# A change to a kernel

A Trainium2 kernel in Tile. Each change is traced through the code before it is run; then its result is given, and at the end why.

## The inputs

From the reference program:

~~~python
D_MODEL = 1024
BATCH = 1
SEQ = 256
DEPTH = 2
N_MIXERS = 2
N_LRU = (DEPTH + 1) // 2
N_FOX = DEPTH // 2
D_RNN = D_MODEL
LRU_BLOCKS = 16
LRU_BLOCK_DIM = D_RNN // LRU_BLOCKS
CONV_WIDTH = 4
LRU_C = 8.0
N_HEADS = 16
HEAD_DIM = D_MODEL // N_HEADS
Q_BLOCK = 128
D_FF = 4 * D_MODEL
EPS = 1e-6
NEG_INF = -1e30
DEPTH_2 = 1
SB_WIDTH = D_MODEL // 2
SB_HEAD_DIM = 64
SB_HEADS = SB_WIDTH // SB_HEAD_DIM
SB_BLOCK = 128
HGRN_WIDTH = D_MODEL // 2
HGRN_HEAD_DIM = 128
HGRN_HEADS = HGRN_WIDTH // HGRN_HEAD_DIM
HGRN_CHUNK = 64
N_EXPERTS = 32
TOP_K = 4
D_FF_2 = D_MODEL
SWIGLU_ALPHA = 1.702
SWIGLU_LIMIT = 7.0
EXPERT_BLOCK = 128
DEEPNORM_ALPHA = (2 * DEPTH_2) ** 0.25
DEEPNORM_BETA = (8 * DEPTH_2) ** -0.25
LN_EPS = 1e-5
RMS_EPS = 1e-6
IN_SPLITS = (SB_WIDTH, SB_WIDTH, SB_WIDTH, HGRN_WIDTH, HGRN_WIDTH, HGRN_WIDTH, HGRN_WIDTH, D_MODEL, D_MODEL)
IN_WIDTH = sum(IN_SPLITS)
_drawn_inputs = setup_inputs
def setup_inputs(seed=0):
    out = dict(first_inputs(seed))
    for name, value in second_inputs(seed + 1).items():
        if name != "x":
            out[name + "_2"] = value
    return out
def setup_inputs(seed=0):
    import zlib
    import numpy as np
    out = dict(_drawn_inputs(seed))
    spreads = {}
    factors = {'mix_norm': 3.349,
     'lru_b_r': 3.881,
     'lru_b_i': 2.952,
     'fox_q_gain': 8.0,
     'fox_k_gain': 7.45,
     'hgrn_lb_logits_2': 28.173,
     'hgrn_norm_g_2': 29.556,
     'router_b_2': 16.643,
     'expert_b_up_2': 26.175,
     'expert_b_down_2': 8.0,
     'ln2_b_2': 2.738}
    for name, (base, spread) in spreads.items():
        noise = np.random.default_rng([zlib.crc32(name.encode()), seed]).standard_normal(out[name].shape)
        drawn = base * np.exp(spread * noise) if base else spread * noise
        out[name] = __import__('jax').numpy.asarray(drawn.astype(out[name].dtype))
    for name, factor in factors.items():
        out[name] = (out[name] * factor).astype(out[name].dtype)
    return out
~~~

## The kernel

This version passes the check below. Parts that the changes do not touch are left out, as marked.

~~~python
from contextlib import ExitStack
import numpy as np
import concourse.bass as bass
import concourse.tile as tile
from concourse import mybir
from concourse._compat import with_exitstack
F32 = mybir.dt.float32
F32R = mybir.dt.float32r
BF = mybir.dt.bfloat16
I32 = mybir.dt.int32
U32 = mybir.dt.uint32
U8 = mybir.dt.uint8
# ... lines 13 to 17 left out
D = 1024
KT = 8
S = 256
DFF = 4096
NE = 32
EPS = 1e-6
LN_EPS = 1e-5
ALPHA = 2.0 ** 0.25
NEG = -1e30
LEVELS = [128, 64, 32, 16, 8, 4, 2, 1]
SLOTS = 64
NA, NF, NG = 5, 4, 2
TAKEN = 118
WIDE = {12: 2}
MIX_ORDER = [2048, 1536, 3072, 0, 512, 1024, 3584, 4096, 4608, 2560, 5120]
def rank_of_position():
    rest = iter(range(2 + len(WIDE), NE))
    return [0, 1] + [WIDE[p] if p in WIDE else next(rest) for p in range(2, NE)]
def phases():
    out, left = [], None
    for p in range(NE):
        if p in WIDE and left is not None:
            out.append(("D", left))
            left = None
        out.append(("U", p))
        if left is not None:
            out.append(("D", left))
        left = p
        if p in WIDE:
            out.append(("D", p))
            left = None
    return out + [("D", left)]
PHASES = phases()
# ... lines 51 to 55 left out
def vector_rows(i):
    rows = {
        "mix_norm": i["mix_norm"], "conv_w": i["lru_conv_w"], "conv_b": i["lru_conv_b"], "b_r": i["lru_b_r"],
        "b_i": i["lru_b_i"], "lam": i["lru_lambda"], "mlp_norm": i["mlp_norm"], "norm_g": i["hgrn_norm_g_2"],
        "ln1_gp": in_pairs(i["ln1_g_2"]), "ln1_bp": in_pairs(i["ln1_b_2"]),
        "lb": i["hgrn_lb_logits_2"], "ln1_g": i["ln1_g_2"], "ln1_b": i["ln1_b_2"],
        "q_gain": np.tile(i["fox_q_gain"], 2), "k_gain": np.tile(i["fox_k_gain"], 2),
    }
    rows = {n: np.asarray(a).reshape(-1, 128) for n, a in rows.items()}
    n = 0
    for name, a in rows.items():
        VROWS[name] = n
        n += a.shape[0]
    return np.concatenate(list(rows.values()))
# ... lines 70 to 73 left out
def shape_constants():
# ... lines 75 to 82 left out
    f["slots"] = np.broadcast_to(1 + np.arange(128), (128, 128))
# ... lines 84 to 95 left out
    f["first"] = block & (i[:, None] % NE == 0)
# ... lines 97 to 112 left out
    return {"cf": np.ascontiguousarray(cf), "cb": bfc, "um": um, "fx": fox.astype(np.float32), "ident": np.eye(128, dtype=np.float32)}
shape_constants()
@with_exitstack
def fused(ctx: ExitStack, tc: tile.TileContext, d, out, dbg=None):
# ... lines 117 to 122 left out
    consts = ctx.enter_context(tc.tile_pool(name="consts", bufs=1))
# ... lines 124 to 127 left out
    class Part:
        def __init__(self, k, n):
            self.ap = area[:, k * 2048:(k + n) * 2048]
        def tile(self, shape, dtype, tag=None, name=None):
            assert shape == [128, self.ap.shape[1]] and dtype == F32
            return self.ap
    parts_A = [Part(0, 2), Part(3, 2), Part(2, 1)]
    singles_A = [Part(k, 1) for k in range(4)]
    def mm(name="mm"):
        return ps.tile([128, 512], F32, tag="mm", name=name)
    def acc(name="acc"):
        return pa.tile([128, 1024], F32, tag="acc", name=name)
    x = xpool.tile([128, 2, D], F32, name="x")
    xf = x.rearrange("p a (k t) -> p (a k) t", t=S)
    ident = consts.tile([128, 128], F32, name="ident")
# ... lines 143 to 145 left out
    ncd = CF["slots"][0]
# ... lines 147 to 151 left out
    def C(name, rows=128):
        o, w = CF[name]
        return cd[:rows, o:o + w] if o < ncd else cf[:rows, o - ncd:o - ncd + w]
# ... lines 155 to 172 left out
    def small_consts(cp):
        pool.dma_start(bf_row, d["fox_b_f"].to_broadcast([128, 16]))
# ... lines 175 to 183 left out
    def log_sigmoid(pl, z, rows, n, tag, aside=False):
        t = [pl.tile([128, n], F32, tag=f"{tag}{i}", name=f"{tag}{i}", bufs=1)[:rows] for i in range(4)]
# ... lines 186 to 218 left out
    def rsqrt(pl, v, shape, tag, bufs=2):
        y = pl.tile(shape, F32, tag=tag + "y", name=tag + "y", bufs=bufs)
        t = pl.tile(shape, F32, tag=tag + "t", name=tag + "t", bufs=bufs)
# ... lines 222 to 227 left out
    def norm_chain(pl, st, mv, tag, bias=True):
        q = pl.tile([128, 5], F32, name=f"{tag}q", bufs=1)
# ... lines 230 to 256 left out
                if next(g, gens) is gens:
                    gens.remove(g)
    def split(dst_h, dst_l, src):
        act.copy(dst_h, src)
# ... lines 261 to 267 stand in the diff
    def load_chunk(pl, key, e, j):
        two = pl in paired
        r = pl.tile([128, 4096 if two else 2048], F32, tag="raw", name="raw")
        if j < KT:
            ap = rows_by(w_up[e, j // 2 * 256:j // 2 * 256 + 256, :], e, 2)
            parts = [(0, ap if two else ap[:, j % 2:j % 2 + 1])]
        else:
# ... lines 275 to 277 left out
            if key == NE - 1 and m == 1:
                ap = parts[0][1]
                n = 4 if two else 2
                parts = [(k * D, ap[:, k:k + 1]) for k in range(n)] if not two else \
                    [(0, ap[:, 0:2])] + [(k * D, ap[:, k:k + 1]) for k in (2, 3)]
# ... lines 283 to 285 left out
        for k in range(2 if two else 1):
            chunk_of[key, j + k] = r[:, k * 2048:(k + 1) * 2048]
        return 2 if two else 1
    def fill(*first_ones):
        for i, pl in first_ones:
            pos, j = ORDER[i]
            load_chunk(pl, pos, pos, j)
# ... lines 293 to 299 stand in the diff
            if j == 0 and pos >= 2:
                e = sp.value_load(ids[0:1, pos:pos + 1], min_val=0, max_val=NE - 1)
                expert_of[pos] = ds(e, 1)
            stream["next"] += load_chunk(pl, pos, pos if pos < 2 else expert_of[pos], j)
# ... lines 304 to 336 left out
    def split_to(h):
        while state["split"] <= min(h, 2 * len(plan) - 1):
# ... lines 339 to 350 left out
            for q in (slice(0, 512), slice(512, 1024)) if i == 0 else (slice(0, 1024),):
                copy, sub = [e[n % len(e)] for e in state["share"]]
                if copy == "d":
                    dve.tensor_copy(wh[:, q], src[:, q])
                else:
                    act.copy(wh[:, q], src[:, q])
                lows.append((i, pool if sub == "p" else dve, wl[:, q], src[:, q], wh[:, q].bitcast(F32)))
# ... lines 358 to 378 left out
    def cols_of(w, c0):
        return [(w[r:r + 512, c0:c0 + 512].rearrange("(k p) c -> p k c", p=128), 4) for r in range(0, D, 512)]
    def rows_of(w, r0, rows):
        return [(w[r:r + 256, :].rearrange("(k p) c -> p k c", p=128), 2) for r in range(r0, r0 + rows, 256)]
# ... lines 383 to 388 left out
    def row_weights(w, r0, rows):
        return Weights(rows_of(w, r0, rows))
    def make_plan():
        w = d["lru_w_in"][0]
        for c0 in (D, D + 512, 0, 512):
            plan.extend(cols_of(w, c0))
        n = len(plan)
        plan.extend(rows_of(d["lru_w_out"][0], 0, D))
        whole.extend(range(n, len(plan)))
        for layer in range(2):
            w1, w2 = d["mlp_w1"][layer], d["mlp_w2"][layer]
            plan.extend(cols_of(w1, 0))
            for g in range(8):
                if g < 7:
                    plan.extend(cols_of(w1, (g + 1) * 512))
                plan.extend(rows_of(w2, g * 512, 512))
            if layer == 0:
                w = d["fox_w_in"][0]
                for g in range(6):
                    if g < 4:
                        for j in range(3):
                            plan.extend(quarter_of(w, j * D + g * 256))
                    if g >= 2:
                        plan.extend(rows_of(d["fox_w_out"][0], 256 * (g - 2), 256))
        for c0 in MIX_ORDER:
            plan.extend(cols_of(d["w_in_2"][0], c0))
        for n in ("w_branch_sb_2", "w_branch_hgrn_2"):
            for g in range(2):
                plan.extend(branch_of(d[n][0], g))
        plan.extend(rows_of(d["w_out_2"][0], 0, D))
    make_plan()
    def three(out_ap, lh, ll, rh, rl, first, last):
        pe.matmul(out_ap, lh, rh, start=first, stop=False, skip_group_check=True)
# ... lines 422 to 452 left out
    def accum(a, w, aH, aL, steps, first):
        for n, (i, k) in enumerate(steps):
            wh, wl = w[i]
            for f in range(KT):
                s = slice(f * 128, (f + 1) * 128)
                three(a[f // 2][:, f % 2], wh[:, s], wl[:, s], aH[:, k, :], aL[:, k, :],
                      first and n == 0 and f % 2 == 0, False)
    def last_banks(a, w, aH, aL, steps, fresh=False):
        split_to(w.half(steps[-1][0]) + 2)
        def bank(b):
            for n, (i, k) in enumerate(steps):
                wh, wl = w.held(i)
                for f in (2 * b, 2 * b + 1):
                    s = slice(f * 128, (f + 1) * 128)
# ... lines 467 to 470 left out
    def operand(bank, scale_col, at=4, rows=True):
        hH = hpool.tile([128, KT, S], F32R, tag="hH", name="hH")
        hL = hpool.tile([128, KT, S], F32R, tag="hL", name="hL")
        if scale_col is not None:
            sums = mp.tile([128, 2, S], F32, name="sums", bufs=1)
        def high(b):
            two = slice(2 * b, 2 * b + 2)
            if scale_col is None:
                act.copy(hH[:, two], xf[:, two])
# ... lines 480 to 482 left out
        def low(b):
            two = slice(2 * b, 2 * b + 2)
# ... lines 485 to 490 left out
        def square(b):
            if scale_col is None:
                return
            sq = sums if b == 0 else mp.tile([128, 2, S], F32, name="sq", bufs=2)
# ... lines 495 to 499 left out
            if b == 3:
                pool.tensor_add(sums[:, 0], sums[:, 0], sums[:, 1])
                dve.tensor_add(sq[:, 0], sq[:, 0], sq[:, 1])
                dve.tensor_add(sums[:, 0], sums[:, 0], sq[:, 0])
            elif b:
                (dve if bank is None and b == 2 else pool).tensor_add(sums, sums, sq)
# ... lines 506 to 528 left out
        def scales():
            p = mm("pss")
            for t in range(2):
                pe.matmul(p[:, t:t + 1], sums[:, 0, t * 128:(t + 1) * 128], ones[:, 0:1],
                          start=(t == 0), stop=True, skip_group_check=True)
            run(norm_scale(p[:, 0:2], rs, rows))
        state["pending"].append((at, scales))
        return hH, hL, rs
    def norm_scale(ss, rs, rows):
# ... lines 538 to 541 left out
        rs.append(y)
        col = [slice(t, t + 1) for t in range(2)]
        dve.tensor_scalar(v, ss, 1.0 / D, EPS, op0=OP.mult, op1=OP.add)
# ... lines 545 to 555 left out
        if rows:
            dg = npool.tile([128, 2, 128], F32, name="dg", tag="junk", bufs=1)
            rs.append(dg)
            for t in range(2):
                dve.tensor_scalar_mul(dg[:, t], ident, y[:, t:t + 1])
# ... lines 561 to 576 left out
    mp = mlp_pool.enter_context(tc.tile_pool(name="mlp", bufs=2, reuse_waits="tile"))
    with tc.tile_pool(name="lru", bufs=1) as lp:
# ... lines 579 to 616 left out
        def gates(g):
# ... lines 618 to 647 left out
        def root(g):
# ... lines 649 to 741 left out
    def mlp(layer, h, scale_col, at=4, rows=True, middle={}):
        hH, hL, rs = h
        NG = DFF // 512
# ... lines 745 to 1022 left out
    with ExitStack() as mixo, ExitStack() as attn:
        mo_ = mixo.enter_context(tc.tile_pool(name="mixo", bufs=1, reuse_waits="tile"))
        mp = attn.enter_context(tc.tile_pool(name="mix", bufs=1, reuse_waits="tile"))
# ... lines 1026 to 1029 left out
        gates = [mo_.tile([128, KT, S], F32, name=f"gate{i}") for i in range(2)]
        hix = ExitStack()
        hip = hix.enter_context(tc.tile_pool(name="hgrnv", bufs=1, reuse_waits="tile"))
# ... lines 1033 to 1035 left out
        cmp_ = cmx.enter_context(tc.tile_pool(name="sums", bufs=1, reuse_waits="tile"))
# ... lines 1037 to 1040 left out
        hi = hip.tile([128, 2, 512], F32, name="hi")
# ... lines 1042 to 1089 left out
        def halves(ap, m):
            return ap.rearrange("p h (b m) -> p (h b) m", m=m).rearrange("p (n two) m -> p n two m", two=2)
        def prepare(li):
# ... lines 1093 to 1102 left out
            cv, zv, qv, kv = (halves(q, m) for q in (cum, zz, hq, hk))
# ... lines 1104 to 1106 left out
            else:
                dve.tensor_sub(cv[:, :, 0], cv[:, :, 0, m - 1:m].to_broadcast([128, 4 * nb, m]), cv[:, :, 0])
# ... lines 1109 to 1112 left out
        def level(li):
            zz = zzs.pop(li)
            if li == 0:
# ... lines 1116 to 1119 left out
                act.copy(scT[:, :, 2, :], p)
            else:
                for t in range(2):
# ... lines 1123 to 1126 left out
                    dve.copy_predicated(scT[:, :, t], um[:, li - 1][:, None, :].to_broadcast([128, 4, 128]), p)
        def diagonal():
            for t in range(2):
# ... lines 1130 to 1133 left out
                dve.copy_predicated(scT[:, :, t], um[:, 7][:, None, :].to_broadcast([128, 4, 128]), p)
        hs = {}
        def hgrn_out():
            ms = mp.tile([128, 8], F32, name="oms")
            po = [mm("pHO").rearrange("p (h e) -> p h e", h=4) for _ in range(2)]
            for t in range(2):
                for hd in range(4):
                    vs = hi[:, :, hd * 128:(hd + 1) * 128]
# ... lines 1142 to 1153 left out
        def hgrn_norm():
# ... lines 1155 to 1158 left out
            for t in range(2):
                on = scT[:, :, t]
                dve.tensor_mul(on, po[t], rr[:, 4 * t:4 * t + 4, None].to_broadcast([128, 4, 128]))
                hs["on"].append(on)
        def hgrn_turn():
            for t in range(2):
                p = mm("pHT").rearrange("p (h t) -> p h t", h=4)
                for hd in range(4):
                    pe.transpose(p[:, hd], hs["on"][t][:, hd], ident)
                s = slice(t * 128, (t + 1) * 128)
# ... lines 1169 to 1171 left out
        def sb_logits(pr):
# ... lines 1173 to 1184 left out
            for q, s in ((pz[0], slice(0, 4)), (pz[1][:, 0:2], slice(4, 6))):
                dve.scalar_tensor_tensor(u[:, s], q, 0.0, u[:, s], op0=OP.max, op1=OP.add)
            pool.tensor_mul(u[:, 0:4], u[:, 0:4], C("before")[:, None, :].to_broadcast([128, 4, 128]))
            act.copy(sh, u)
# ... lines 1189 to 1218 left out
        act.copy(kT, p)
        p = tmj(1024, [lambda: level(1), None, lambda: prepare(3)])
        act.copy(sv, p)
        sb_logits(0)
        for s in range(4):
            hooks = [None, lambda s=s: level(2 + s), lambda s=s: (sb_sums(s), prepare(4 + s))]
            if s < 3:
                i, g = divmod(s, 2)
                p = fm(3584 + s * 512, hooks)
                (act.copy if g else dve.tensor_copy)(gates[i][:, 4 * g:4 * g + 4], p)
            else:
                p = tmj(2560, hooks)
                act.copy(hi, p)
            sb_values(s)
            if s < 3:
                sb_logits(s + 1)
        sbx.close()
# ... lines 1236 to 1242 stand in the diff
        second = ctx.enter_context(tc.tile_pool(name="second", bufs=NG // 2, side="right", reuse_waits="tile"))
# ... lines 1244 to 1250 stand in the diff
        hgrn_out()
        hix.close()
        mH = hpool.tile([128, KT, S], F32R, tag="hH", name="mH")
        mL = hpool.tile([128, KT, S], F32R, tag="hL", name="mL")
        def branch(i, g, wn, hooks=None):
            s = slice(4 * g, 4 * g + 4)
# ... lines 1257 to 1259 left out
            dve.tensor_mul(gates[i][:, s], gates[i][:, s], p)
            if i == 1:
                dve.tensor_add(gates[1][:, s], gates[0][:, s], gates[1][:, s])
                split(mH[:, s], mL[:, s], gates[1][:, s])
        state["share"] = ("a", "dp")
        branch(0, 0, "w_branch_sb_2", [hgrn_norm])
        hgrn_turn()
        branch(0, 1, "w_branch_sb_2")
# ... lines 1268 to 1274 stand in the diff
        sp.dma_start(rwr, d["router_w_2"][0].rearrange("(k p) e -> p k e", p=128))
        rbr = npool.tile([128, NE], F32, name="rbr", tag="rs")
        sp.dma_start(rbr, d["router_b_2"].to_broadcast([128, NE]))
        branch(1, 0, "w_branch_hgrn_2")
        state["share"] = ("a", "d")
        branch(1, 1, "w_branch_hgrn_2")
        mixo.close()
# ... lines 1282 to 1288 stand in the diff
        for g in range(4):
            sp.dma_start(bias[32 * g:32 * g + 32], d["expert_b_up_2"][0][:, g % 2 * D:g % 2 * D + D])
        route_b = mo.tile([128, 2, 128], BF, name="route_b")
        upto_b, ones_b = route_b[:, 0], route_b[:, 1]
# ... lines 1293 to 1295 left out
        dve.tensor_scalar_mul(ident_a, ident, ALPHA)
# ... lines 1297 to 1299 left out
        def router_weights():
            for n, name in enumerate(("ln1_g", "ln1_b")):
                col = V[:, VROWS[name]:VROWS[name] + KT, None].to_broadcast([128, KT, NE])
# ... lines 1303 to 1306 left out
        def router_centre(rsum):
# ... lines 1308 to 1310 left out
            dve.scalar_tensor_tensor(rwc, p[:, 0:1].to_broadcast([128, KT, NE]), -1.0 / D, rw2[:, 0],
# ... lines 1312 to 1317 left out
        def steps_of(w, steps, t, c, first=False, last=False):
            s = slice(c * 512, (c + 1) * 512)
            for n, (i, k) in enumerate(steps):
                wh, wl = w.held(i)
                three(a[t, c], mH[:, k, t * 128:(t + 1) * 128], mL[:, k, t * 128:(t + 1) * 128],
                      wh[:, s], wl[:, s], first and n == 0, last and n == len(steps) - 1)
        def out_proj(w, steps, first=False):
            for i, k in steps:
                w[i]
                for t in range(2):
                    for c in range(2):
                        steps_of(w, [(i, k)], t, c, first and k == 0)
        out_proj(w, [(i, i) for i in range(4)], True)
        w = row_weights(d["w_out_2"][0], 512, 512)
        out_proj(w, [(0, 4), (1, 5)])
        wp2x.close()
        rawE = ctx.enter_context(tc.tile_pool(name="rawE", bufs=1, side="right", reuse_waits="tile"))
        paired.append(rawE)
# ... lines 1336 to 1342 stand in the diff
            for k in range(KT):
                pe.matmul(a[t, k // 4][:, k % 4 * 128:k % 4 * 128 + 128], xf[:, k, t * 128:(t + 1) * 128], ident_a,
                          start=False, stop=False, skip_group_check=True)
# ... lines 1346 to 1352 left out
        xs = [n3f[:, t * D:t * D + D].rearrange("p (k t) -> p k t", k=KT) for t in range(2)]
        st = mo.tile([128, 2, 2, 6], F32, name="st")
        mv = mo.tile([128, 2, 2], F32, name="mv")
        M4 = mo.tile([128, 2, 4, NE], BF, name="M4")
        M = M4[:, :, 0]
        lg = mo.tile([128, 2, NE], F32, name="lg")
        m8 = mo.tile([128, 2, 8], F32, name="m8")
        RG = mo.tile([128, 2, 2, NE], F32, name="RG")
        rn, nm, norms = {}, {}, {}
        def residual(t, c):
            steps_of(w, [(2, 6), (3, 7)], t, c, last=True)
            def add():
                if t and c:
                    dve.bn_stats(st[:, t, c], a[t, c])
                act.copy(x[:, t, c * 512:(c + 1) * 512], a[t, c])
# ... lines 1368 to 1370 left out
        def cross(t, c):
            p = acc("pT")[:, :512]
            for k in range(4):
                pe.transpose(p[:, k * 128:(k + 1) * 128], x[:, t, (4 * c + k) * 128:(4 * c + k + 1) * 128], ident)
            act.copy(xs[t][:, 4 * c:4 * c + 4], p.rearrange("p (k t) -> p k t", k=4))
# ... lines 1376 to 1385 left out
        def chosen():
# ... lines 1387 to 1389 left out
            dve.tensor_tensor(oh, C("experts")[:, None, None, :].to_broadcast([128, 2, 4, NE]),
                              top[:, :, 8:12, None].to_broadcast([128, 2, 4, NE]), op=OP.is_equal)
            with nc.allow_low_precision("zeros and ones"):
                dve.tensor_reduce(M, oh.rearrange("p t j e -> p t e j"), AX.X, OP.add)
        def spread(P, rc, s0):
            dve.tensor_tensor(P, C("slots")[:, None, s0:s0 + SLOTS].to_broadcast([128, 2, SLOTS]),
                              rc.to_broadcast([128, 2, SLOTS]), op=OP.is_equal)
# ... lines 1397 to 1410 left out
        paired.append(rawC)
        fill((14, rawC))
        first_sel = hpool.tile([128, 2, SLOTS], F32R, tag="hH", name="first_sel")
        pls[0], pls[1] = mm("pl"), mm("pl")
# ... lines 1415 to 1424 left out
        act.copy(first_sel, C("first")[:, :, None].to_broadcast([128, 2, SLOTS]))
        for t in range(2):
            for c in range(2):
                h = slice(c * 512, (c + 1) * 512)
# ... lines 1429 to 1434 left out
        early_hps = [[bank("hp") for _ in range(2)]]
        first_bias(early_hps, first_sel.rearrange("p b s -> p (b s)"))
        warm = mm("warm")
# ... lines 1438 to 1444 stand in the diff
        pe.matmul(pr[:, 1], upto_b, M[:, 1], start=False, stop=True, skip_group_check=True)
        keep_warm(2)
# ... lines 1447 to 1458 stand in the diff
    Q = ml.tile([128, 2, NE], F32R, name="Q")
    cnt = ml.tile([128, 1], F32, name="cnt")
    ids = ml.tile([1, NE], I32, name="ids")
    lst = ml.tile([1, 2, 16], I32, name="ovlst")
    novi = ml.tile([1, 1], I32, name="novi")
    wk = ctx.enter_context(tc.tile_pool(name="moewk", bufs=2, reuse_waits="tile"))
    gcol, bcol = [V[:, VROWS[n]:VROWS[n] + KT, None].to_broadcast([128, KT, SLOTS]) for n in ("ln1_gp", "ln1_bp")]
    def first_gather(P, xT, of):
        xp = x.rearrange("t a (m p j) -> t a m j p", m=4, j=2)
        for s in of:
            p = mm("pX").rearrange("p (k s) -> p k s", k=KT)
            for k in range(s.start, s.stop):
                for t in range(2):
                    pe.matmul(p[:, k], xp[:, t, k // 2, k % 2], P[:, t], start=(k == s.start and t == 0),
                              stop=(k == s.stop - 1 and t == 1), skip_group_check=True)
            if s.stop == 2:
                for k in range(2):
                    act.activation(xT[:, k], p[:, k], AF.Identity, scale=vc("ln1_gp", k), bias=vc("ln1_bp", k))
                continue
# ... lines 1478 to 1491 stand in the diff
        for i, t in ((0, 0), (1, 0), (0, 1), (1, 1), (2, 0), (2, 1)):
            for k in range(KT):
                pe.matmul(p[:, k], n3p[:, i, t, k // 2, k % 2], P[:, t],
                          start=(i + k + t == 0), stop=(i == 2 and t == 1), skip_group_check=True)
        for s in (slice(0, 4), slice(4, 8)):
            dve.tensor_mul(xT[:, s], p[:, s], gcol[:, s])
            dve.tensor_add(xT[:, s], xT[:, s], bcol[:, s])
    def gate_slots(P, gc):
        G = wk.tile([128, 2, 2, SLOTS], F32, name="G", bufs=1)
        for t in range(2):
            dve.tensor_scalar_mul(G[:, t], P[:, t, None, :].to_broadcast([128, 2, SLOTS]), gc[:, t])
        return G
    def turned_gates(G, PT, psum=mm):
        p = psum("pG")
        for t in range(2):
            pe.transpose(p[:, t * 128:(t + 1) * 128], G[:, t].rearrange("p a s -> p (a s)"), ident)
        gcol = wk.tile([128, 1], F32, name="gcol", bufs=4)
        dve.tensor_reduce(gcol, p[:, :S], AX.X, OP.add)
        dve.tensor_scalar(PT, p[:, :S], 0.0, None, op0=OP.is_gt)
        return gcol
    def first_layer(hps, xTs, sel, chunks, release):
        if sel is not None:
            first_bias(hps, sel)
        for k in range(KT):
            w = chunks(k)
            for hp, xT in zip(hps, xTs):
                for b in range(2):
                    for g in range(2):
                        c0 = g * D + b * 512
                        pe.matmul(hp[b][64 * g:64 * g + 64], xT[:, k],
                                  w[:, c0:c0 + 512], start=False, stop=(k == KT - 1), skip_group_check=True)
            release(k)
    def gated(hp, second=False):
        hv = [p.rearrange("p (j two) -> p j two", two=2) for p in hp]
        xall = wk.tile([128, 2, 256], F32, name="xl", bufs=1)
        xl = [xall[:, b] for b in range(2)]
        both = wk.tile([128, 2, 256], F32, name="sgm2", tag="xT") if second else \
            wk.tile([128, 2, 256], F32, name="sgm", bufs=1)
        sgm = [both[:, b] for b in range(2)]
        def gate(b):
            dve.tensor_scalar_min(sgm[b], hv[b][:, :, 0], 7.0)
            act.activation(sgm[b], sgm[b], AF.Sigmoid, scale=1.702)
        def clip(b):
            dve.tensor_scalar(xl[b], hv[b][:, :, 1], 7.0, -7.0, op0=OP.min, op1=OP.max)
        def gated_x(b):
            dve.scalar_tensor_tensor(sgm[b], hv[b][:, :, 0], 7.0, sgm[b], op0=OP.min, op1=OP.mult)
        def product(b):
            dve.scalar_tensor_tensor(xl[b], xl[b], 1.0, sgm[b], op0=OP.add, op1=OP.mult)
# ... lines 1540 to 1548 left out
    def turned(xl, psum=mm, tag="sgm"):
        p = psum("paT").rearrange("p (i t) -> p i t", i=4)
        rows = xl.rearrange("t b j -> t (b j)").rearrange("t (p i) -> t i p", i=4)
        aT = wk.tile([128, 4, 128], F32, name="aT", tag="xT") if tag == "xT" else \
            wk.tile([128, 4, 128], F32, name="aT", tag="sgm", bufs=1)
        for i in range(4):
            pe.transpose(p[:, i], rows[:, i], ident)
        for i in (0, 2):
            act.copy(aT[:, i:i + 2], p[:, i:i + 2])
        return aT
    def second_layer(aT, chunks, release, banks=None, behind=None):
# ... lines 1560 to 1562 left out
        py = [b() if callable(b) else b for b in banks]
        for q in range(4):
            w = chunks(KT + q)
            for i in range(2):
# ... lines 1567 to 1570 left out
                for c in range(2):
                    pe.matmul(py[c], aT[:, j, g * 64:(g + 1) * 64],
                              w[:, i * D + c * 512:i * D + c * 512 + 512], start=(kt == 0), stop=(kt == KT - 1),
# ... lines 1574 to 1577 left out
    def keep(py, gcol, y=None):
        y = wk.tile([128, D], F32R, name="y", bufs=1) if y is None else y
        for c in range(2):
            s, h = slice(c * 512, (c + 1) * 512), slice(64 * c, 64 * c + 64)
# ... lines 1582 to 1585 left out
    def combine(y, PT):
        for t in range(2):
            for c in range(2):
                s = slice(c * 512, (c + 1) * 512)
                p = mm("pC")
# ... lines 1591 to 1597 stand in the diff
        for t in range(2):
            pe.matmul(pc[:, 1, 0:1], M4[:, t].rearrange("p a e -> p (a e)"), ones_b[:, 0:1],
                      start=False, stop=(t == 1), skip_group_check=True)
        krow = wk.tile([128, NE], F32, name="krow", bufs=1)
        dve.scalar_tensor_tensor(krow, pc[:, 0], 32.0, C("tie"), op0=OP.mult, op1=OP.add)
        dve.tensor_copy(cnt, pc[:, 1, 0:1])
        kcol = wk.tile([128, 1], F32, name="kcol", bufs=1)
        dve.scalar_tensor_tensor(kcol, cnt, 32.0, C("tiecol"), op0=OP.mult, op1=OP.add)
        rk = wk.tile([128, 1], F32, name="rk", bufs=1)
        tmp32 = wk.tile([128, NE], F32, name="tmp32", bufs=1)
        dve.tensor_scalar(tmp32, krow, kcol, 0.0, op0=OP.is_gt, op1=OP.add, accum_out=rk)
        rk2 = wk.tile([128, 2], F32, name="rk2", bufs=1)
        dve.scalar_tensor_tensor(rk2, rk.to_broadcast([128, 2]), 1.0, C("block"), op0=OP.add, op1=OP.mult)
        dve.tensor_tensor(Q, C("ranks")[:, None, :].to_broadcast([128, 2, NE]),
                          rk2[:, :, None].to_broadcast([128, 2, NE]), op=OP.is_equal)
    def number_experts():
        pid = mm("pid")
        pe.matmul(pid[:1, :NE], C("idcol", 32), Q[:32, 0].bitcast(F32), start=True, stop=True)
        dve.tensor_copy(ids, pid[:1, :NE])
    def by_token():
        prg = mm("prg")
        for n in range(2):
            for t in range(2):
                pe.transpose(prg[:32, n * 256 + t * 128:n * 256 + (t + 1) * 128], RG[:, n, t], ident)
        act.copy(RGT[:32], prg[:32].rearrange("p (n t) -> p n t", n=2))
    def by_position():
        prp = mm("prp").rearrange("p (n t e) -> p n t e", n=8, t=2)
        for n in range(2):
            for t in range(2):
                pe.matmul(prp[:, n, t], RGT[:32, n, t * 128:(t + 1) * 128], Q[:32, 0].bitcast(F32), start=(n + t == 0), stop=True,
                          skip_group_check=True)
        dve.tensor_copy(RP, prp[:, 0:2])
    def gates_of_tokens():
        gs = wk.tile([128, 2], F32, name="gs", bufs=1)
        gn = wk.tile([128, 2], F32, name="gn", bufs=1)
# ... lines 1633 to 1636 left out
        dve.tensor_mul(lg, lg, M)
        dve.tensor_reduce(gs, lg, AX.X, OP.add)
        dve.reciprocal(gs, gs)
        for t in range(2):
            dve.tensor_scalar_mul(RG[:, 1, t], lg[:, t], gs[:, t:t + 1])
    def residual_sum():
        for c in range(2):
            s = slice(c * 512, (c + 1) * 512)
            gain = mm("pg")
            for k in range(4):
                pe.matmul(gain[:, k * 128:(k + 1) * 128], vc("ln1_g", 4 * c + k).to_broadcast([128, 128]), ident,
# ... lines 1648 to 1658 stand in the diff
        cum = wk.tile([1, 2 * NE], F32, name="ovcum", bufs=1)
        both = wk.tile([1, 2, 16, 2 * NE], BF, name="ovboth", tag="y", bufs=1)
        eq, es = both[:, 0], both[:, 1]
        pcp = mm("pcp")
        for h in range(2):
            s = slice(h * NE, (h + 1) * NE)
            pe.matmul(pcp[:1, s], cnt[:32], Q[:32, 0].bitcast(F32), start=(h == 0), stop=True, skip_group_check=True)
        dve.tensor_tensor(ov, pcp[:1, :2 * NE], C("caps", 1), op=OP.is_gt)
        dve.tensor_tensor_scan(cum, ones[:1, 0:1].to_broadcast([1, 2 * NE]), ov, 0.0, op0=OP.mult, op1=OP.add)
        dve.tensor_copy(novi, cum[:, 2 * NE - 1:])
        dve.tensor_tensor(eq, cum[:, None, :].to_broadcast([1, 16, 2 * NE]),
                          C("sixteen", 1)[:, :, None].to_broadcast([1, 16, 2 * NE]), op=OP.is_equal)
        dve.tensor_mul(eq, eq, ov[:, None, :].to_broadcast([1, 16, 2 * NE]))
        lstf = wk.tile([1, 16], F32, name="lstf", bufs=1)
        for n, name in enumerate(("pairs", "places")):
            dve.tensor_mul(es, eq, C(name, 1)[:, None, :].to_broadcast([1, 16, 2 * NE]))
# ... lines 1675 to 1678 left out
    for pos in range(NE):
        us_of[pos] = [(no + j, j) for j in range(2 if pos in WIDE else 1)]
        no += len(us_of[pos])
    ready = {}
    def columns(pos):
        src = RG if pos < 2 else RP
        return src[:, 0, :, pos:pos + 1], src[:, 1, :, pos:pos + 1]
    def spread_units(pos):
        for no, j in us_of[pos]:
            ready[no] = {"P": wk.tile([128, 2, SLOTS], BF, name="P")}
            spread(ready[no]["P"], columns(pos)[0], j * SLOTS)
    def spread_gates(no, pos):
        ready[no]["G"] = gate_slots(ready[no]["P"], columns(pos)[1])
    def gather_units(pos):
        for no, _ in us_of[pos]:
            ready[no]["xT"] = wk.tile([128, KT, SLOTS], F32, name="xT")
            gather(ready[no]["P"], ready[no]["xT"])
# ... lines 1696 to 1722 stand in the diff
        sel = wk.tile([128, 2, SLOTS], F32R, name="sel", tag="xl", bufs=1)
        dve.tensor_copy(sel, q.bitcast(F32).to_broadcast([128, 2, SLOTS]))
        return sel.rearrange("p g s -> p (g s)")
    hps_of, aT_of, xl_of = {}, {}, {}
    def select_next(n):
        if n + 1 < len(PHASES) and PHASES[n + 1][0] == "U":
            p = PHASES[n + 1][1]
            sels.append(select(Q[:, :, p:p + 1]))
    def handed_back(pos, j):
        load_to(NUMBER[pos, j] + 1 + len(slots))
        for f in later.get((pos, j), ()):
            f()
    def first_of(n, pos):
        units = us_of[pos]
        go_on = PHASES[n + 1] if PHASES[n + 1] == ("D", pos - 1) else None
        def release(j):
            handed_back(pos, j)
            if j == 0 and go_on:
# ... lines 1741 to 1747 stand in the diff
                if pos + 1 < NE:
                    spread_units(pos + 1)
        hps_of[pos] = [[bank("hp") for _ in range(2)] for _ in units] if pos else early_hps
        first_layer(hps_of[pos], [ready[no]["xT"] for no, _ in units], sels.pop() if pos else None,
                    lambda j: chunk_of.pop((pos, j)), release)
        if pos in WIDE:
            xl_of[pos] = gated(hps_of[pos][0])
        for k, (no, _) in enumerate(units):
            if k:
                spread_gates(no, pos)
# ... lines 1758 to 1764 stand in the diff
        def kept(j):
            if j not in held:
                held[j] = chunk_of.pop((pos, j))
            return held[j]
        def release(j):
            handed_back(pos, j)
        if pos not in aT_of:
# ... lines 1772 to 1774 left out
        if len(units) == 1:
            select_next(n)
        for k, (no, _) in enumerate(units):
# ... lines 1778 to 1782 left out
            if more:
                aT_of[pos] = turned(xl_of.pop(pos))
                select_next(n)
            if waiting:
                combine(*waiting.pop())
            waiting.append((keep(py, ready[no]["g"]), ready[no]["PT"]))
            del ready[no]
    ln2 = []
    def gains():
        ln2.append(second.tile([128, 4, D], F32, tag="raw", name="ln2"))
        for n in range(2):
            sp.dma_start(ln2[0][:, n], d["ln2"][n:n + 1].to_broadcast([128, D]))
    later[NE - 3, 10] = [gains]
    fin, rs = {}, {}
    def sums(parts):
        for t, c in parts:
            fin[t, c] = mm("fin")
            pe.matmul(fin[t, c], ident, x[:, t, c * 512:(c + 1) * 512], start=True, stop=False)
    halves_of = [slice(0, 512), slice(512, 1024)]
    def last_norm(y, PT, root):
        u = area[:, :2 * D].rearrange("p (t c) -> p t c", t=2)
        q = wk.tile([128, 16], F32, name="lnq", bufs=1)
        st = wk.tile([128, 2, 2, 6], F32, name="lnst", bufs=1)
        gain, bias = ln2[0][:, 0], ln2[0][:, 1]
        mv = q[:, 0:4].rearrange("p (t n) -> p t n", n=2)
# ... lines 1808 to 1814 stand in the diff
        dve.tensor_scalar_add(v, mv[:, :, 1], LN_EPS)
        def scaled(t, c):
            s = halves_of[c]
            dve.scalar_tensor_tensor(u[:, t, s], fin[t, c], mean[:, t:t + 1], gain[:, s], op0=OP.add, op1=OP.mult)
        def finish(t, c):
            s = halves_of[c]
            dve.scalar_tensor_tensor(u[:, t, s], u[:, t, s], ys[:, t:t + 1], bias[:, s], op0=OP.mult, op1=OP.add)
            sp.dma_start(out[0, t * 128:(t + 1) * 128, s], u[:, t, s])
        if root:
            act.activation(ys, v, AF.Sqrt)
        else:
            dve.tensor_scalar(ys.bitcast(I32), v.bitcast(I32), -0.5, 1597463007.0, op0=OP.mult, op1=OP.add)
        dve.tensor_scalar_mul(mean, mv[:, :, 0], -1.0)
        dve.tensor_scalar_mul(w, v, -0.5)
        scaled(0, 0)
        if root:
            dve.reciprocal(ys, ys)
        for _ in range(1 if root else 3):
            dve.tensor_mul(h, ys, ys)
            dve.tensor_mul(h, h, w)
            dve.scalar_tensor_tensor(ys, h, 1.5, ys, op0=OP.add, op1=OP.mult)
        finish(0, 0)
# ... lines 1837 to 1842 stand in the diff
            pe.matmul(fin[t, c], PT[:, t * 128:(t + 1) * 128], y[:, halves_of[c]], start=False, stop=False)
    def last_gate():
# ... lines 1845 to 1853 stand in the diff
    def one_bank():
        p = bank("py")
        return [p[0:64], p[64:128]]
    def two_banks():
        return [lambda c=c: bank("py")[64 * c:64 * c + 64] for c in range(2)]
    for n, (kind, pos) in enumerate(PHASES):
# ... lines 1860 to 1864 left out
    y, PT = waiting.pop()
    last_norm(y, PT, True)
# ... lines 1867 to 1869 left out
    with tc.For_i(0, n_over, 1) as i:
# ... lines 1871 to 1873 left out
        rc = wk.tile([128, 2, 2, 1], F32, name="rc", bufs=1)
# ... lines 1875 to 1878 left out
        for j in range(2):
            xT = wk.tile([128, KT, SLOTS], F32, name="xT")
            PTo = first.tile([128, S], F32R, tag="raw", name="PTo")
            yo = first.tile([128, D], F32R, tag="raw", name="yo")
            P = wk.tile([128, 2, SLOTS], BF, name="P")
            spread(P, rc[:, 0], j * SLOTS)
            gather(P, xT)
            g = turned_gates(gate_slots(P, rc[:, 1]), PTo)
            hp = [bank("hp") for _ in range(2)]
            def chunks(k):
                load_chunk(singles_A[k % 4], "over", ds(e, 1), k)
                return chunk_of["over", k]
            first_layer([hp], [xT], select(Q[:, :, ds(place, 1)]), chunks, lambda k: None)
# ... lines 1892 to 1898 stand in the diff
def kernel(**inputs):
    import concourse.bacc as _bacc
    import concourse.tile as _tile
# ... lines 1902 to 1905 left out
    values.update(laid_out(inputs))
    values.update(shape_constants())
# ... lines 1908 to 1910 left out
    out = nc.dram_tensor("out_0_dram", (1, S, D), F32, kind="ExternalOutput").ap()
# ... lines 1912 to 1915 left out
~~~

## The check

Each version is built for the chip and then run in the instruction-level simulator with its race detector on. The run must end, and the outputs must be finite and agree with the reference within bounds. A version can fail by a data race, a semaphore race, a deadlock, NaN or inf, wrong values, a read of memory that it has not written, or a refusal by the build. The simulator fills memory that was never written with NaN and refuses most reads of bytes that still belong to an earlier tile. Tile gives a tile its slot at its first write; tiles of one tag take their slots in the order in which the code first writes them, while other ready work may be reordered; a deadlock over slots is found when the kernel is built. The race detector takes semaphore waits and drains, with what follows from them, as order. Queue order serves between TensorE's matmuls and transposes, except in the row-tile case below; on another engine it does not order a compute instruction's write after an earlier compute instruction's read, whatever the distance. It also counts as data races, when nothing orders them, two engines on one PSUM bank and 32-partition quadrant, reads included; two matmuls from different row tiles of one tiling mode into one bank and quadrant; and two Pool instructions in which different Q7 cores both read or both write the same 16 partitions, the cores being counted from each operand's start partition. A wait on an engine's compute instruction covers its earlier compute instructions. Most reads of SBUF or PSUM bytes last written under another tensor's name are refused, padding included.

## Change 1, to the kernel above

~~~diff
--- before.py
+++ after.py
@@ -261,7 +261,7 @@
         dve.tensor_sub(dst_l, src, dst_h.bitcast(F32))
     w_up, w_dn = d["expert_w_up_2"][0], d["expert_w_down_2"][0]
     stream = {"next": 0}
-    chunk_of, expert_of, paired = {}, {}, []
+    chunk_of, expert_of, paired, one_by_one = {}, {}, [], {}
     def rows_by(ap, e, n):
         return ap.rearrange("(p n) c -> p n c", n=n) if isinstance(e, int) else \
             ap.rearrange("o (p n) c -> (o p) n c", n=n)
@@ -293,7 +293,7 @@
     def load_to(n):
         while stream["next"] < min(n, 12 * NE):
             i = stream["next"]
-            pl = slots[i % len(slots)]
+            pl = one_by_one.get(i, slots[i % len(slots)])
             if pl in paired and n < i + 2:
                 break
             pos, j = ORDER[i]
@@ -1236,7 +1236,7 @@
         cmx.close()
         first = ctx.enter_context(tc.tile_pool(name="first", bufs=NF // 2, side="right", reuse_waits="tile"))
         paired.append(first)
-        fill((0, first), (2, first))
+        fill((4, first), (6, first))
         state["ahead"] = 3
         p = fm(5120, [lambda: level(6), lambda: level(7), diagonal])
         lvx.close()
@@ -1244,7 +1244,7 @@
         paired.append(second)
         paired.extend(parts_A[:2])
         assert state["loaded"] == TAKEN, (state["loaded"], len(plan))
-        fill((4, second), (6, parts_A[0]))
+        fill((0, parts_A[0]), (8, second))
         act.activation(gates[0], gates[0], AF.Sigmoid)
         act.activation(gates[1][:, :4], gates[1][:, :4], AF.Sigmoid)
         act.activation(gates[1][:, 4:], p, AF.Sigmoid)
@@ -1268,7 +1268,7 @@
         attn.close()
         third = ctx.enter_context(tc.tile_pool(name="third", bufs=1, side="right", reuse_waits="tile"))
         paired.append(third)
-        fill((10, third))
+        fill((12, third))
         mb = ctx.enter_context(tc.tile_pool(name="bias", bufs=1, side="right", reuse_waits="tile"))
         bup = mb.tile([128, D], F32R, name="bup")
         rwr = npool.tile([128, KT, NE], F32, name="rwr", tag="rB", bufs=1)
@@ -1282,7 +1282,7 @@
         mo = ctx.enter_context(tc.tile_pool(name="moe", bufs=1, side="right", reuse_waits="tile"))
         rawD = ctx.enter_context(tc.tile_pool(name="rawD", bufs=1, side="right", reuse_waits="tile"))
         paired.append(rawD)
-        fill((8, rawD))
+        fill((10, rawD))
         n3 = mo.tile([128, 3, 2, D], BF, name="n3")
         n3f = n3.rearrange("p i t c -> p (i t c)").bitcast(F32)
         bias = n3f[:, 2 * D:]
@@ -1336,7 +1336,7 @@
         fill((18, rawE))
         rsum = router_weights()
         split_to(w.half(3))
-        fill((12, parts_A[1]), (16, parts_A[2]))
+        fill((2, parts_A[1]), (16, parts_A[2]))
         act.copy(bup, bias)
         dve.tensor_sub(bup[64:128], bias[64:128], bup[64:128].bitcast(F32))
         for t in range(2):
@@ -1438,7 +1438,7 @@
         def keep_warm(n):
             for _ in range(n):
                 pe.matmul(warm[:, :128], ones, ones, start=True, stop=True, skip_group_check=True)
-        keep_warm(4)
+        keep_warm(7)
         pr = mm("prk").rearrange("p (a e) -> p a e", e=NE)
         pe.matmul(pr[:, 0], upto_b, M[:, 0], start=True, stop=True, skip_group_check=True)
         pe.matmul(pr[:, 1], ones_b, M[:, 0], start=False, stop=False, skip_group_check=True)
@@ -1447,12 +1447,14 @@
         P0 = mo.tile([128, 2, SLOTS], F32, name="P0")
         dve.tensor_mul(RG[:, 0], pr[:, 0:2], M)
         spread(P0, RG[:, 0, :, 0:1], 0)
+        dve.tensor_copy(M4[:, :, 1:4], M[:, :, None, :].to_broadcast([128, 2, 3, NE]))
         dump("lg", lg)
     dense.close()
     rawF = ctx.enter_context(tc.tile_pool(name="rawF", bufs=1, side="right", reuse_waits="tile"))
     fill((17, rawF))
-    slots = [first] * 4 + [second] * 2 + [parts_A[0]] * 2 + [rawD] * 2 + [third] * 2 + [parts_A[1]] * 2 + \
+    slots = [parts_A[0]] * 2 + [parts_A[1]] * 2 + [first] * 4 + [second] * 2 + [rawD] * 2 + [third] * 2 + \
         [rawC] * 2 + [parts_A[2], rawF] + [rawE] * 2
+    one_by_one.update({len(slots) + n: Part(n if n < 2 else n + 1, 1) for n in range(4)})
     stream["next"] = len(slots)
     ml = ctx.enter_context(tc.tile_pool(name="moel", bufs=1, reuse_waits="tile"))
     RP = ml.tile([128, 2, 2, NE], F32, name="RP")
@@ -1478,14 +1480,15 @@
             dve.tensor_mul(xT[:, s], p[:, s], gcol[:, s])
             dve.tensor_add(xT[:, s], xT[:, s], bcol[:, s])
     def three_parts(t):
-        for c in range(2):
-            s = slice(c * 512, (c + 1) * 512)
-            r = wk.tile([128, 512], F32, name="r", tag=("xl", "sgm")[c], bufs=1)
-            hi, mid, lo = [n3[:, i, t, s] for i in range(3)]
-            act.copy(hi, x[:, t, s])
-            dve.tensor_sub(r, x[:, t, s], hi)
-            act.copy(mid, r)
-            dve.tensor_sub(lo, r, mid)
+        halves = [slice(0, 512), slice(512, 1024)]
+        rest = [wk.tile([128, 512], F32, name="r", tag=g, bufs=1) for g in ("xl", "sgm")]
+        for s in halves:
+            act.copy(n3[:, 0, t, s], x[:, t, s])
+        for r, s in zip(rest, halves):
+            dve.tensor_sub(r, x[:, t, s], n3[:, 0, t, s])
+            act.copy(n3[:, 1, t, s], r)
+        for r, s in zip(rest, halves):
+            dve.tensor_sub(n3[:, 2, t, s], r, n3[:, 1, t, s])
     def gather(P, xT):
         n3p = n3.rearrange("t i a (m p j) -> t i a m j p", m=4, j=2)
         p = mm("pX").rearrange("p (k s) -> p k s", k=KT)
@@ -1591,7 +1594,6 @@
                 pe.matmul(p, PT[:, t * 128:(t + 1) * 128], y[:, s], start=True, stop=True)
                 dve.tensor_add(x[:, t, s], x[:, t, s], p)
     def rank_experts():
-        dve.tensor_copy(M4[:, :, 1:4], M[:, :, None, :].to_broadcast([128, 2, 3, NE]))
         pc = mm("pcnt").rearrange("p (a e) -> p a e", e=NE)
         pe.matmul(pc[:, 0], ones_b, M[:, 0], start=True, stop=False, skip_group_check=True)
         pe.matmul(pc[:, 0], ones_b, M[:, 1], start=False, stop=True, skip_group_check=True)
@@ -1648,11 +1650,23 @@
                           start=(k == 0), stop=True, skip_group_check=True)
             for t in range(2):
                 dve.scalar_tensor_tensor(x[:, t, s], x[:, t, s], ALPHA, gain, op0=OP.mult, op1=OP.mult)
+    def biases():
+        rows = wk.tile([128, D], F32, name="rows", tag="y", bufs=1)
+        pool.dma_start(rows[:NE], d["expert_b_down_2"][0])
+        pool.dma_start(rows[32:33], d["ln1_b_2"])
+        gates = wk.tile([128, 2, S], F32, name="gates", tag="xT")
+        pool.memset(gates[32:33, 1], ALPHA)
+        prg = mm("prg")
+        for t in range(2):
+            pe.transpose(prg[:32, t * 128:(t + 1) * 128], RG[:, 1, t], ident)
+        act.copy(gates[:32, 1], prg[:32, :S])
+        summed.extend([rows, gates])
     def start_sum(c):
+        rows, gates = summed
         s = slice(c * 512, (c + 1) * 512)
         for t in range(2):
             p = mm("pbd")
-            pe.matmul(p, RGT[:33, 1, t * 128:(t + 1) * 128], rows[:33, s], start=True, stop=True)
+            pe.matmul(p, gates[:33, 1, t * 128:(t + 1) * 128], rows[:33, s], start=True, stop=True)
             dve.tensor_add(x[:, t, s], x[:, t, s], p)
     def list_overflow():
         ov = wk.tile([1, 2 * NE], F32, name="ov", bufs=1)
@@ -1696,27 +1710,23 @@
     def turn_gates(no, psum):
         ready[no]["PT"] = wk.tile([128, S], F32R, name="PT")
         ready[no]["g"] = turned_gates(ready[no]["G"], ready[no]["PT"], psum)
-    waiting = []
-    sels = []
+    waiting, sels, summed = [], [], []
     ready[0] = {"P": P0}
     ready[0]["xT"] = wk.tile([128, KT, SLOTS], F32, name="xT")
-    first_gather(P0, ready[0]["xT"], (slice(0, 2), slice(2, 5)))
-    rows = wk.tile([128, D], F32, name="rows", tag="y", bufs=1)
-    pool.dma_start(rows[:NE], d["expert_b_down_2"][0])
-    pool.dma_start(rows[32:33], d["ln1_b_2"])
+    first_gather(P0, ready[0]["xT"], (slice(0, 2),))
+    rank_experts()
+    first_gather(P0, ready[0]["xT"], (slice(2, 5),))
+    number_experts()
     RGT = wk.tile([128, 2, S], F32, name="RGT", tag="xT")
-    pool.memset(RGT[32:33], ALPHA)
-    rank_experts()
     later = {
-        (0, 0): [number_experts],
-        (0, 1): [lambda: first_gather(P0, ready[0]["xT"], (slice(5, 8),))],
-        (0, 2): [lambda: three_parts(0)],
-        (0, 3): [lambda: three_parts(1)],
-        (0, 4): [gates_of_tokens],
+        (0, 0): [lambda: three_parts(0), lambda: three_parts(1)],
+        (0, 1): [lambda: first_gather(P0, ready[0]["xT"], (slice(5, 8),)), gates_of_tokens],
+        (0, 5): [lambda: sels.append(select(Q[:, :, 1:2]))],
         (1, 1): [by_token],
         (1, 3): [by_position],
-        (1, 4): [residual_sum],
-        (1, 7): [lambda: start_sum(0), lambda: start_sum(1)],
+        (2, 1): [residual_sum],
+        (4, 4): [biases],
+        (4, 7): [lambda: start_sum(0), lambda: start_sum(1)],
         (3, 5): [list_overflow],
     }
     def select(q):
@@ -1741,7 +1751,7 @@
                 xl_of[pos - 1] = gated(hps_of.pop(pos - 1)[0])
             if j == (1 if pos == NE - 1 else 3) and waiting:
                 combine(*waiting.pop())
-            if j == 5 and go_on:
+            if j == (4 if pos == NE - 1 else 5) and go_on:
                 aT_of[pos - 1] = turned(xl_of.pop(pos - 1))
             if j == 6:
                 spread_gates(units[0][0], pos)
@@ -1758,7 +1768,8 @@
             turn_gates(no, bank if pos == NE - 1 else mm)
         if pos + 1 < NE:
             gather_units(pos + 1)
-        select_next(n)
+        if pos:
+            select_next(n)
     def second_of(n, pos, middle=None):
         units = us_of[pos]
         held = {}
@@ -1808,7 +1819,8 @@
         mean, v, w, ys, h = [q[:, 4 + 2 * i:6 + 2 * i] for i in range(5)]
         for c in range(2):
             for t in range(2):
-                pe.matmul(fin[t, c], PT[:, t * 128:(t + 1) * 128], y[:, halves_of[c]], start=False, stop=True)
+                if root:
+                    pe.matmul(fin[t, c], PT[:, t * 128:(t + 1) * 128], y[:, halves_of[c]], start=False, stop=True)
                 dve.bn_stats(st[:, t, c], fin[t, c])
         for t in range(2):
             dve.bn_aggr(mv[:, t], st[:, t].rearrange("p a b -> p (a b)"))
@@ -1837,6 +1849,8 @@
         for t, c in ((0, 1), (1, 0), (1, 1)):
             scaled(t, c)
             finish(t, c)
+        for t, c in ((0, 0), (0, 1), (1, 0), (1, 1)) if root else ():
+            act.copy(x[:, t, halves_of[c]], fin[t, c])
     def join():
         y, PT = waiting.pop()
         for t, c in ((1, 0), (1, 1), (0, 0), (0, 1)):
@@ -1845,9 +1859,9 @@
         xl_of[NE - 1] = gated(hps_of[NE - 1][0], True)
     def last_turn():
         aT_of[NE - 1] = turned(xl_of.pop(NE - 1), bank, "xT")
-    later[NE - 1, 6] = [lambda: sums([(1, 0), (1, 1)])]
-    later[NE - 2, KT] = [last_gate, lambda: sums([(0, 0)])]
-    later[NE - 2, KT + 1] = [lambda: sums([(0, 1)])]
+    later[NE - 1, 5] = [lambda: sums([(1, 0), (1, 1)])]
+    later[NE - 1, 6] = [lambda: sums([(0, 0), (0, 1)])]
+    later[NE - 2, KT] = [last_gate]
     later[NE - 2, KT + 2] = [last_turn]
     later[NE - 1, KT] = [lambda: act.preload_act_table_set("sqrt_and_others")]
     later[NE - 1, KT + 1] = [join]
@@ -1892,7 +1906,7 @@
             py = second_layer(turned(gated(hp)), chunks, None)
             combine(keep(py, g, yo), PTo)
         sums([(t, c) for t in range(2) for c in range(2)])
-        last_norm(y, PT, False)
+        last_norm(None, None, False)
 _INS = ['mlp_w1', 'mlp_w2', 'lru_w_in', 'lru_w_r', 'lru_w_i', 'lru_w_out', 'fox_w_in', 'fox_b_f', 'fox_w_out',
         'w_in_2', 'w_branch_sb_2', 'w_branch_hgrn_2', 'w_out_2', 'ln1_b_2', 'router_w_2', 'router_b_2',
         'expert_w_up_2', 'expert_b_up_2', 'expert_w_down_2', 'expert_b_down_2']
~~~

### Trace

1. Hunks in order.
 - `one_by_one` joins the dicts; `load_to` picks its pool from it.
 - Fills are renumbered: 4 and 6 to `first`, 0 to `parts_A[0]`, 8 to `second`, 12 to `third`, 10 to `rawD`, 2 to `parts_A[1]`.
 - `keep_warm(7)`; the `M4[:, :, 1:4]` copy moves ahead of `dense.close()`.
 - `slots` is reordered; four single `Part`s are added for chunks 20 to 23.
 - `three_parts` is reordered (tags xl, sgm).
 - `biases` is new (tags y, xT, one mm bank); `start_sum` reads its tiles.
 - `rank_experts` and `number_experts` run before the loop; the `later` table changes.
 - `turned` for position 30 goes to j 4; `select_next` is guarded by `pos`.
 - `last_norm` gets `if root` and copies `fin` into `x`; `sums` moves earlier; the overflow call passes None.

2. Do the fills agree with `slots`? The list is parts_A[0] 0-1, parts_A[1] 2-3, first 4-7, second 8-9, rawD 10-11, third 12-13, rawC 14-15, parts_A[2] 16, rawF 17, rawE 18-19. Length is 20, as before. Every fill index hits its pool, and each paired fill starts on an even index. `paired.extend(parts_A[:2])` precedes both area fills. The mapping holds.

3. `Part(n if n < 2 else n + 1, 1)` gives blocks 0, 1, 3, 4 for chunks 20 to 23. Chunks 0, 1 sit in `Part(0, 2)` and 2, 3 in `Part(3, 2)`, so each new chunk lands on the block of the chunk 20 earlier. First trip: `handed_back(0, 0)` calls `load_to(21)`; i=20 is not in `paired`, so one block of 2048 loads after the k=0 matmuls that read block 0. Trip (0,2) writes block 3, the old chunk 2. i=24 returns to `first`, paired, and waits for n=26. At i=40 `parts_A[0]` is paired and needs n=42, which comes after chunk 21 is handed back. The shape assert sees 2048 in both. The area accesses are dependencies of one tile, so the write waits for the matmul reads.

4. Chunk 20 is now loaded at (0,0), and `handed_back` calls `load_to` before its hooks. Does `sp.value_load(ids[0:1, pos:pos + 1]...)` come before `ids` is written? `number_experts()` now stands before `later`, after `rank_experts()` has written Q, so `dve.tensor_copy(ids, ...)` precedes. Under the old table this would have been an unwritten read; the move closes it.

5. `rank_experts` reads M4 in all four groups. The copy now stands in the dense block, after M is reduced, and M4 lives in `mo`, which stays open. Only `M4[:, :, 1:4]` is written, from group 0, so input and output do not overlap.

6. xT tag, two slots, in write order: xT0 (first_gather), xT1 (end of U0), RGT (by_token at (1,1)), xT2, xT3, xT4, `gates` (4,4), xT5. RGT needs xT0 gone: first layer 0 is over. xT2 needs a slot after layer 1 and by_position (1,3): over. `gates` needs xT3 gone: layer 3 is over. xT5 follows layer 4 and start_sum (4,7). No tile waits on a later one.

7. RGT lost its memset of row 32. Its readers: `by_position` takes `RGT[:32, ...]`, and `by_token` writes rows 0-31 for both n. `start_sum` now reads `gates[:33, 1]`: rows 0-31 from `act.copy(gates[:32, 1], prg[:32, :S])`, row 32 from `pool.memset`. `rows[:33]` comes from two DMAs. All read bytes are written under those names; GpSimd touches only SBUF here.

8. y tag, one slot. `rows` is first written at (4,4). In U4, release(3) runs `combine(*waiting.pop())` for D2's y, so that y has been read before j 4; D3's `keep` comes after (4,7). `ovboth` at (3,5) likewise follows U3's combine at j 3. The slot chain is free of a cycle.

9. Is `x` scaled before any expert output is added? Phases run U0, U1, D0, U2, D1. The first combine is at U2 j 3; `residual_sum` runs at (2,1). The unscaled x is read by `three_parts` at (0,0) and `first_gather` at (0,1), both earlier. `start_sum` only adds, so (4,7) is a sound place.

10. `gates_of_tokens` at (0,1) writes `RG[:, 1]` before `spread_gates` at j 6 of U0 and before by_token. In the old table it ran at (0,4), also early enough.

11. xl tag: `r` twice in (0,0), then sel at (0,5), then `gated` at (1,0). The sel is read by `first_bias` at the start of U1, ahead of `gated`. `if pos` stops a second sel at the end of U0; D0 still appends the one for position 2. `sels.pop()` always finds the right tile.

12. `three_parts` keeps hi, then r = x - hi, mid, lo = r - mid, per half with its own r. Same values; the reads of r precede the next call's tiles. n3 is complete before `gather` for position 1.

13. Tail: `turned` moves to j 4 so that its mm bank is asked for before `sums` at 5 and 6. Four `fin` banks had to be held together before too. Afterwards position 31 uses `bank` in `turn_gates` and `last_turn`. D29's y is combined at U31 j 1, so x is whole when `sums` reads it; D30 arrives by `join`, D31 by `last_norm`. Lines 1778-1782 are left out, but printed mm calls after j 6 are none.

14. `last_norm(…, True)` ends with `act.copy(x, fin)`, after DVE's `scaled` reads; Tile orders the two engines on each bank. In the loop, `fin` is read after a matmul with `stop=False` and no closing one. Would that be refused? The Trainium skill says in its PSUM page that the last-matmul flag has no observable effect on the chip; of a simulator check it does not say. That body executes only when `n_over` exceeds 0. The former loop summed an x that lacked D30, by the printed `join`, yet passed, which suggests zero trips on this input. Some doubt remains here.

15. `keep_warm(7)` adds three closed matmuls to a bank that nothing reads in the printed lines. No effect on values.

16. Weighing: the riskiest new access is the `value_load` of `ids` at (0,0), closed by the `number_experts()` line before the loop; next is the single load over halves of the area, closed by block numbers and tile dependencies. What is left is the open PSUM group in the overflow loop. The forecast is that the version passes.

Verdict before the run: it passes the check (chance of passing: 83 in 100).

### Result

The version passed the check. It also gave the right result on a Trainium2 chip.

## Why change 1 passed

A near version read memory that it had not written, or went out of bounds:

~~~text
RuntimeError: Attempt to read data for sbuf tensor ids_8853 (id: 840) accessed memory that's potentially conflicting with
  - cd_73 (line 147, id: 9)
~~~

From that version to this one:

~~~diff
--- before.py
+++ after.py
@@ -1717,7 +1717,8 @@
     rank_experts()
     first_gather(P0, ready[0]["xT"], (slice(2, 5),))
+    number_experts()
     RGT = wk.tile([128, 2, S], F32, name="RGT", tag="xT")
     later = {
-        (0, 0): [number_experts, lambda: three_parts(0), lambda: three_parts(1)],
+        (0, 0): [lambda: three_parts(0), lambda: three_parts(1)],
         (0, 1): [lambda: first_gather(P0, ready[0]["xT"], (slice(5, 8),)), gates_of_tokens],
         (0, 5): [lambda: sels.append(select(Q[:, :, 1:2]))],
~~~

The riskiest place is chunk 20. `one_by_one` gives it the single `Part(0, 1)`, so `if pl in paired and n < i + 2` no longer holds it back. `handed_back(0, 0)` calls `load_to(0 + 1 + 20)`, that is `load_to(21)`, and loads chunk 20 at once.

By the printed phases U0 (8 chunks), U1 (8) and D0 (4), chunk 20 is position 2, j 0, so it runs `sp.value_load(ids[0:1, pos:pos + 1]...)`. `ORDER` and `NUMBER` themselves are left out. In `handed_back` the `load_to` line stands before the loop over `later`, so a `number_experts` listed at (0, 0) is traced after that read.

The standalone `number_experts()` before `later` puts `dve.tensor_copy(ids, pid[:1, :NE])` first. `rank_experts()`, two lines above, has already written Q.

The near version kept `number_experts` in the (0, 0) list, and its message names a read of `ids_8853` over bytes of `cd_73`. With no write of `ids` traced earlier, the bytes still carried the older tensor. The message names the tensor and not the reader; this `value_load` is the only read of `ids` in the printed lines.

In the earlier kernel chunk 20 went to `first`, which is paired and needs n = 22. It loaded at (0, 1), after the (0, 0) hook. The rule comes from the code's order of calls and from the message.

The trace in hindsight. Step 4 decided it: it found that `handed_back` loads before its hooks run, and that the moved call writes `ids` first. Step 3 supplied the numbers, `load_to(21)` and the unpaired chunk 20. 

Step 14 left open the matmul group without a closing `stop=True`; the result shows that neither the build nor the run refused it. Its "zero trips" is an inference, and whether the loop body ran is not shown. Step 13 leaned on left-out lines (1778-1782).

To carry over. When a prefetch is made finer, so that a chunk loads one hand-back earlier, recompute which hand-back triggers each load that reads an index tile, and check that the tile's write is traced before that call and not in a hook that runs after it.
